# A change to a kernel

A Trainium2 kernel in Tile. Each change is traced through the code before it is run; then its result is given, and at the end why.

## The inputs

From the reference program:

~~~python
D_MODEL = 1024
BATCH = 1
SEQ = 1024
DEPTH = 2
CHUNK = 64
Q_BLOCK = 128
N_MIXERS = 2
N_HEADS = 16
HEAD_DIM = 64
D_ATT = N_HEADS * HEAD_DIM
SSM_GROUP = 16
D_SSM = D_MODEL
N_GROUPS = D_SSM // SSM_GROUP
STATE = 64
_FF_RAW = -(-8 * D_MODEL // 3)
D_FF = -(-_FF_RAW // 256) * 256
N_FOX = (DEPTH + 1) // 2
N_S5 = DEPTH // 2
EPS = 1e-6
DT_MIN = 1e-3
DT_MAX = 1e-1
kernel_name = 'hybrid_fox_s5_sandwich_trunk'
~~~

The reference program's inputs, by name, type and shape:

~~~text
x: float32 [1, 1024, 1024]
fox_w_in: float32 [1, 1024, 4112]
fox_b_f: float32 [1, 16]
fox_q_gain: float32 [1, 64]
fox_k_gain: float32 [1, 64]
fox_w_out: float32 [1, 1024, 1024]
s5_w_in: float32 [1, 1024, 1024]
s5_log_dt: float32 [1, 64]
s5_lam_re: float32 [1, 64, 64]
s5_lam_im: float32 [1, 64, 64]
s5_b_re: float32 [1, 64, 64, 16]
s5_b_im: float32 [1, 64, 64, 16]
s5_c_re: float32 [1, 64, 16, 64]
s5_c_im: float32 [1, 64, 16, 64]
s5_d: float32 [1, 1024]
s5_w_glu: float32 [1, 1024, 1024]
s5_w_out: float32 [1, 1024, 1024]
mix_pre_gain: float32 [2, 1024]
mix_post_gain: float32 [2, 1024]
ffn_pre_gain: float32 [2, 1024]
ffn_post_gain: float32 [2, 1024]
ffn_w_gate: float32 [2, 1024, 2816]
ffn_w_up: float32 [2, 1024, 2816]
ffn_w_down: float32 [2, 2816, 1024]
~~~

## The kernel

This version passes the check below. Parts that the changes do not touch are left out, as marked.

~~~python
import math
from contextlib import ExitStack, nullcontext
import concourse.bass as bass
import concourse.tile as tile
from concourse import mybir
from concourse.masks import make_identity
from concourse._compat import with_exitstack
F32 = mybir.dt.float32
F32R = mybir.dt.float32r
AF = mybir.ActivationFunctionType
ALU = mybir.AluOpType
P = 128
D = 1024
NT = 8
NH = 16
HD = 64
FF = 2816
NF = FF // P
EPS = 1e-6
NEG = -1e30
NPG = 38
LNEXP = 'natural_log_exp_and_others'
MAGIC = 1.5 * 2.0 ** 23
PROJ = (0, 1)
AHEAD = 30
GP = 0
AX = 1.0
LAG = 8
PTB = (2,)
PVB = (3,)
def f32(ap):
    return ap.bitcast(F32)
class Rings:
    def __init__(self, tc, pool, n):
        self.pool, self.n, self.uid, self.r = pool, n, 0, {}
    def set(self, **rings):
        for k, v in rings.items():
            self.r[k] = [list(v), 0]
    def widen(self, ring, pg):
        l, k = self.r[ring][0], self.r[ring][1] % len(self.r[ring][0])
        self.set(**{ring: l[k:k + 1] + [pg] + l[k + 1:] + l[:k]})
    def __call__(self, ring, shape=(P, D), dt=F32):
        r = self.r[ring]
        pg = r[0][r[1] % len(r[0])]
        r[1] += 1
        self.uid += 1
        return self.pool.tile(list(shape), dt, tag=f"p{pg}", name=f"{ring}_{self.uid}")
class Half:
    def __init__(self, parts, hf):
        self.t, self.c = parts, slice(hf * 512, hf * 512 + 512)
    def __getitem__(self, i):
        return self.t[i[1] // 4][:, i[1] % 4, self.c]
class Operands:
    def __init__(self, T):
        self.T, self.F = T, {}
        self.tiles = {n: T.hp.tile([P, 2, 4, 512], F32R, tag="H", name=T.nm(n)) for n in ("B11", "B21", "B22", "T1")}
    def hold(self, n, i):
        if (n, i) not in self.F:
            self.F[n, i] = self.T.R("hold", (P, 4, 256))
        return self.F[n, i]
    def split(self, n, c, src):
        nc, t = self.T.nc, self.tiles[n]
        nc.scalar.copy(t[:, 0, :, c], src)
        nc.vector.tensor_sub(t[:, 1, :, c], src, f32(t[:, 0, :, c]))
    def put(self, xn, tb, banks):
        T, nc = self.T, self.T.nc
        V = nc.vector
        c, h, ch = slice(tb % 4 * P, tb % 4 * P + P), tb % 4 // 2, slice(tb % 2 * P, tb % 2 * P + P)
        ps = []
        for k0 in (0, 4):
# ... lines 71 to 84 left out
    def late(self, n):
        V, F = self.T.nc.vector, self.F
        pages = [[self.T.R("ops", (P, 2, 512), F32R) for _ in range(2)] for _ in range(2)]
        self.tiles[n] = pages
        for h in range(2):
# ... lines 90 to 94 left out
            for kh in range(2):
                s, c = src[:, 2 * kh:2 * kh + 2], slice(h * 256, h * 256 + 256)
                hi, lo = pages[0][kh][:, :, c], pages[1][kh][:, :, c]
                self.T.nc.scalar.copy(hi, s)
                V.tensor_sub(lo, s, f32(hi))
    def __call__(self, n, k):
        t = self.tiles[n]
        if isinstance(t, list):
            return t[0][k // 2][:, k % 2], t[1][k // 2][:, k % 2]
        return t[:, 0, k], t[:, 1, k]
def weave(*streams):
    st = [[g, 0.0, max(t, 1e-6)] for g, t in streams]
    while st:
        s = min(st, key=lambda e: e[1] / e[2])
        try:
            s[1] += next(s[0])
        except StopIteration:
            st.remove(s)
def run(g):
    for _ in g:
        pass
def chain(*gs):
    for g in gs:
        yield from g
class Trunk:
    def __init__(self, ctx, tc, A, out):
        self.tc, self.nc, self.A, self.out = tc, tc.nc, A, out
        nc = self.nc
        mk = lambda name, bufs, **k: ctx.enter_context(tc.tile_pool(name=name, bufs=bufs, **k))
        self.cst = mk("cst", 1)
        self.hp = mk("hp", 4)
        self.pp = mk("pp", 1)
        self.sm = mk("sm", 4)
        self.sq = mk("sq", 1)
        self.ps = mk("ps", 1, space=bass.MemoryType.PSUM).tile([P, 8 * 512], F32, name="ps")
        self.nS, self.slots = 0, (0, 2)
        self.dr = mk("dr", 1, space=bass.MemoryType.DRAM)
        self.uid = 0
        self.R = Rings(tc, self.pp, NPG)
        self.R.set(raw=[0, 1, 2], wh=[3, 4], wl=[5, 6])
        self.B = {}
        c = self.cst
        self.ident = c.tile([P, P], F32, name="ident")
        make_identity(nc, self.ident)
        nc.scalar.preload_act_table_set("sqrt_and_others")
        self.eps = c.tile([P, 1], F32, name="eps")
        nc.vector.memset(self.eps, EPS)
        self.one = c.tile([P, 1], F32, name="one")
        nc.vector.memset(self.one, 1.0)
        self.lsub, self.proj = nc.vector, PROJ
        self.W, self.loaded, self.cut, self.taken, self.done = [], [], [], 0, {None}
    def nm(self, s):
        self.uid += 1
        return f"{s}{self.uid}"
    def S(self, name, shape=(P, D)):
        self.nS += 1
        return self.bank(self.slots[self.nS % len(self.slots)], 2, shape)
    def bank(self, i, n, shape):
        m = 1
        for x in shape[1:]:
            m *= x
        ps = self.ps[:, i * 512:i * 512 + m]
        if len(shape) == 3:
            ps = ps.rearrange("p (a b) -> p a b", b=shape[2])
        elif len(shape) == 4:
            ps = ps.rearrange("p (a b c) -> p a b c", b=shape[2], c=shape[3])
        return ps
    def pb(self, ring, shape=(P, 512)):
        r = self.B.setdefault(ring, [0])
        bank = ring[r[0] % len(ring)]
        r[0] += 1
        return self.bank(4 + bank, 1, shape)
    def small(self, name, shape=(P, 1)):
        return self.sm.tile(list(shape), F32, tag=name, name=self.nm(name))
    def dram(self, name, shape):
        return self.dr.tile(list(shape), F32, tag=name, name=name)
    def bcast(self, v, n, parts=P):
        return bass.AP(tensor=v.tensor, offset=v.offset, ap=[[0, parts], [1, n]])
    def plan(self, *items):
        self.W += items
    def _load(self, i):
        if i < len(self.W) and i == len(self.loaded) and self.W[i][3] in self.done:
            src, shape = self.W[i][:2]
            raw = self.R(self.W[i][5] if len(self.W[i]) > 5 else "raw", shape)
            self.sp = self.nc.sync.dma_start(raw, src)
            self.loaded.append(raw)
    def _cut(self, i):
        if i < len(self.W) and i == len(self.cut) and self.W[i][4] in self.done:
            self._load(i)
            src, shape, rings = self.W[i][:3]
            raw = self.loaded[i]
            if rings is None:
                self.cut.append(raw)
                return
            if callable(rings):
                self.cut.append(rings(raw))
            else:
                h, l = self.R(rings[0], shape, F32R), self.R(rings[1], shape, F32R)
                self.split(h, l, raw)
                self.cut.append((h, l))
            self._load(i + 1)
            self._load(i + 2)
    def split(self, h, l, src):
        with self.tc.high_priority(-100):
            self.nc.scalar.copy(h, src)
            self.lsub.tensor_sub(l, src, f32(h))
    def take(self, ahead=1):
        i = self.taken
        self.taken += 1
        for j in range(i, i + 1 + ahead):
            self._cut(j)
        return self.cut[i]
    def cols(self, W, col):
        return (W[:, col:col + P].rearrange("(k p) n -> p k n", p=P), (P, 8, P), ("wh", "wl"), None, None)
    def rows(self, W, row, rings):
        return (W[row:row + P, :], (P, D), rings, None, None)
    def mm3(self, ps, lh, ll, rh, rl, start, stop):
        mm = self.nc.tensor.matmul
        mm(ps, lh, rh, start=start, stop=False)
        mm(ps, lh, rl, start=False, stop=False)
        mm(ps, ll, rh, start=False, stop=stop)
    def fm(self, ps, w, hT, half, step=4):
        wh, wl = w
        h, l = hT[half]
        for k in range(8):
            self.mm3(ps, wh[:, k, :], wl[:, k, :], h[:, k, :], l[:, k, :], k == 0, k == 7)
            if k % step == step - 1:
                yield 0.65 * step
    def new_hT(self):
        return [tuple(self.hp.tile([P, 8, 512], F32R, tag="H", name=self.nm("hT")) for _ in range(2))
                for _ in range(2)]
    def rstd(self, src, junk, part=None, out=None):
        nc = self.nc
        V = nc.vector
        ss = self.small("ss")
        s = slice(0 if part is None else 512, D)
        nc.scalar.activation(junk[:, s], src[:, s], AF.Square, accum_out=ss)
        if part is not None:
# ... lines 233 to 235 left out
        v, t, rr = self.small("vv"), self.small("tt"), self.small("rr") if out is None else out
        V.tensor_scalar(v, ss, -0.5 / D, -0.5 * EPS, op0=ALU.mult, op1=ALU.add)
        V.reciprocal(rr, rt)
        V.scalar_tensor_tensor(t, rr, v, rr, op0=ALU.mult, op1=ALU.mult)
        V.scalar_tensor_tensor(rr, t, 1.5, rr, op0=ALU.add, op1=ALU.mult)
        return rr
    def norm(self, src, gain, out, pool=False):
        nc = self.nc
        rr = self.rstd(src, out)
        if pool:
            nc.gpsimd.tensor_mul(out, src, gain)
            self.poolop = nc.gpsimd.tensor_scalar(out, out, rr, 1.0, op0=ALU.mult, op1=ALU.mult)
        else:
            nc.vector.scalar_tensor_tensor(out, src, rr, gain, op0=ALU.mult, op1=ALU.mult)
    def to_fm(self, xn, hl, banks):
        nc = self.nc
        for k0 in (0, 4):
            ps = self.pb(banks, (P, 4, P))
            for k in range(4):
                nc.tensor.transpose(ps[:, k, :], xn[:, (k0 + k) * P:(k0 + k + 1) * P], self.ident)
            h, l = hl(k0)
            nc.scalar.copy(h, ps)
            nc.vector.tensor_sub(l, ps, f32(h))
    def hT_dst(self, hT, tb):
        h, l = hT[tb // 4]
        c = (tb % 4) * P
        return lambda k0: (h[:, k0:k0 + 4, c:c + P], l[:, k0:k0 + 4, c:c + P])
    def gain(self, ring, v):
        g = self.R(ring)
        self.nc.sync.dma_start(g, self.bcast(v, D))
        return g
    def fox_setup(self):
        nc, A, c = self.nc, self.A, self.cst
        self.bones = c.tile([P, P], F32R, name="bones")
# ... lines 270 to 272 left out
        self.cmask = c.tile([P, P], F32, name="cmask")
# ... lines 274 to 277 left out
        for nm_, s in (("fox_q_gain", HD ** -0.5), ("fox_k_gain", 1.0)):
            t = c.tile([P, 1], F32, name=nm_ + "c")
# ... lines 280 to 285 left out
        self.bf = c.tile([NH, 1], F32, name="bf")
# ... lines 287 to 289 left out
        raw = self.R("wr", (P, 8, NH))
# ... lines 291 to 296 left out
        nc, R = self.nc, self.R
# ... lines 298 to 300 left out
        for hf in range(2):
# ... lines 302 to 313 left out
    def forget_sum(self):
        nc = self.nc
        z, t1, ones = self.fgt
        nc.scalar.activation(t1, z, AF.Abs)
        nc.scalar.activation(t1, t1, AF.Exp, scale=-1.0)
        nc.scalar.activation(t1, t1, AF.Ln, bias=self.one[0:NH])
        nc.vector.tensor_scalar_mul(z, z, -1.0)
        nc.vector.scalar_tensor_tensor(t1, z, 0.0, t1, op0=ALU.max, op1=ALU.add)
        nc.vector.tensor_tensor_scan(z, ones, t1, 0.0, op0=ALU.mult, op1=ALU.add)
        nc.sync.dma_start(self.negc, z)
    def qk_proj(self, w, hT, hf, st):
        nc = self.nc
        if "p" not in st:
            st["p"] = [self.R(f"p{i}", dt=F32R) for i in st["pages"]]
        ps = self.pb(self.proj)
        yield from self.fm(ps, w, hT, hf)
        X, Y = st[hf] = self.R("pt", (P, 2, 512)), self.R("pt", (P, 2, 512), F32R)
        with self.tc.high_priority(AHEAD):
            nc.scalar.activation(X[:, 0], ps, AF.Square)
            nc.vector.tensor_copy(X[:, 1], ps)
        nc.scalar.copy(Y[:, 0], X[:, 0])
        nc.vector.tensor_sub(Y[:, 1], X[:, 0], f32(Y[:, 0]))
    def qk_norm(self, which, hf, st):
        nc = self.nc
        X, Y = st[hf]
        p2 = self.pb(self.proj)
# ... lines 340 to 365 left out
        def tr(hf):
            p2 = self.pb(self.proj, (P, 4, 2, HD))
            for i in range(4):
                tb = hf * 4 + i
                nc.tensor.transpose(p2[:, i].rearrange("p a b -> p (a b)"), vf[:, tb * P:tb * P + P], self.ident)
            nc.scalar.copy(vt[hf][:, :, :, 0:HD], p2)
            nc.vector.tensor_sub(vt[hf][:, :, :, HD:P], p2, f32(vt[hf][:, :, :, 0:HD]))
        for hf in range(2):
# ... lines 374 to 425 left out
        for hf in range(2):
# ... lines 427 to 442 left out
        def load_bias(h):
            An[h] = self.R("An")
            nc.sync.dma_start(An[h], self.bcast(self.negc[h:h + 1, :], D))
# ... lines 446 to 524 left out
        self.R.set(pt=list(range(25, 29)))
        att = self.attend(c, o)
        held = [next(att)]
        def until(hp):
            while held and held[0][1] <= hp:
                yield held[0][0]
                held.clear()
                for x in att:
                    held.append(x)
                    break
# ... lines 535 to 544 left out
    def pre_out(self, n):
        self.wo_pre = []
        for _ in range(n):
            self.wo_pre.append(self.take())
            yield 2.0
    def out_proj(self, xload, gpost, gpre, x_d, order=range(8), ops=None):
        nc, R = self.nc, self.R
# ... lines 552 to 557 left out
        def after(tb, ps):
            x, y = R("x"), R("y")
            nc.sync.dma_start(x, xload(tb))
            self.norm(ps, g1, y)
            nc.vector.tensor_add(x, x, y)
            nc.sync.dma_start(x_d[:, tb, :], x)
            y = R("y")
            self.norm(x, g2, y)
            return y
        def turn(t, y):
            if ops:
                ops.put(y, t, (0, 1, 2, 3))
            else:
                self.to_fm(y, self.hT_dst(hT, t), (0, 1, 2, 3))
        pend = []
        for tb in order:
# ... lines 574 to 584 left out
    def ffn_plan(self, i, g_d, extra=()):
        A = self.A
# ... lines 587 to 594 left out
        def rows(r):
            return (Wd[r * P:r * P + P, :], (P, D), None, None, None)
        def sums(first, second):
            def cut(raw):
                b = self.cut[-1]
                t, h, l = self.R("t"), self.R("wdh", sh, F32R), self.R("wdl", sh, F32R)
                if second:
                    V.tensor_sub(t[:, hi], b[:, hi], b[:, lo])
                    V.tensor_sub(t[:, lo], raw[:, hi], t[:, hi])
                    V.tensor_sub(t[:, hi], raw[:, lo], t[:, lo])
                else:
                    V.tensor_sub(t[:, lo], raw, b[:, hi])
                    V.tensor_sub(t[:, hi], b[:, hi], b[:, lo])
                self.split(h, l, t.rearrange("p (a c) -> p a c", a=2))
                return h, l
            return cut
        def ga(x, k0=None):
            src = g_d[x][k0].rearrange("p (a c) -> p a c", a=2) if x < 3 else g_d[3][k0:min(k0 + 2, n)].rearrange("k p c -> p k c")
            m = src.shape[1]
            self.plan((src, (P, m, 512), ("gh", "gl"), None, None, "gr"))
# ... lines 615 to 627 left out
    def gate_up(self, B, g_d, beside=iter(()), when=lambda p, s: False):
        nc, R = self.nc, self.R
        V = nc.vector
        n = NF // 2
        raws, S, E, Z, U = {}, {}, {}, {}, {}
        def load(p, m):
            if p < n:
                raws[p, m] = [self.take(0) for _ in range(2)]
        def split(ring, names, key, src):
            if ring == "a2":
                t = R("a2", (P, 2, 4, P), F32R)
                h, l = t[:, 0], t[:, 1]
            else:
                h, l = R("ah", (P, 8, P), F32R), R("al", (P, 8, P), F32R)
            nc.scalar.copy(h, src)
            V.tensor_sub(l, src, f32(h))
            for i, x in enumerate(names):
                s = slice(4 * i, 4 * i + 4)
                E[key + (x,)] = h[:, s], l[:, s]
        def e1(p, m):
            split("a", ("A11", "A12"), (p, m), raws[p, m][0])
        def sa(p, m):
            r1, r2 = raws[p, m]
            t = S[p, m] = R("S", (P, 8, P))
            V.tensor_add(t[:, 0:4], r2[:, 0:4], r2[:, 4:8])
            V.tensor_sub(t[:, 4:8], t[:, 0:4], r1[:, 0:4])
            split("a", ("S1", "S2"), (p, m), t)
        def sb(p, m):
            t, r2 = raws[p, m]
            V.tensor_sub(t[:, 0:4], t[:, 0:4], r2[:, 0:4])
            V.tensor_sub(t[:, 4:8], t[:, 4:8], S.pop((p, m))[:, 4:8])
            split("a", ("S3", "S4"), (p, m), t)
        def e4(p, m):
            split("a2", ("A22",), (p, m), raws.pop((p, m))[1][:, 4:8])
        def mm(p, m, a, b, bank, start):
            h, l = E.pop((p, m, a))
            for k in range(4):
                bh, bl = B(b, k)
                for i, (x, y) in enumerate(((h, bh), (h, bl), (l, bh))):
                    nc.tensor.matmul(bank, x[:, k], y, start=start and k == i == 0, stop=True, skip_group_check=True)
# ... lines 668 to 679 left out
        for p in range(n):
            bank = {(x, m): self.bank(i + m, 1, (P, 512)) for x, i in (("X", p % 2 * 2), ("Y", 4), ("Z", 6)) for m in (0, 1)}
            z = [[R(r) for _ in range(2)] for r in ("s", "up")]
            def silu(m, x, src=None):
                if not m:
                    nc.scalar.activation(x, x if src is None else src, AF.Silu)
            def times(i, c, by=None):
                s, u = z[0][i][:, c], z[1][i][:, c]
                V.tensor_mul(s, s, u if by is None else by)
            for s in range(14):
# ... lines 690 to 692 left out
                X, Y, Q = (bank[i, m] for i in "XYZ")
# ... lines 694 to 742 left out
    def down(self, finish, begin=lambda tb, m: None, beside=iter(()), steps=((),) * 4, extra=0, last=3):
        nc, R = self.nc, self.R
        V = nc.vector
        n = NF // 2
        lo, hi = slice(0, 512), slice(512, 1024)
        m = {tb: R("m") for tb in (4, 5, 6, 7, 0, 1, 2, 3)}
        X, Y = ([self.bank(2 * tb + i, 1, (P, 512)) for tb in range(4)] for i in (0, 1))
        def mm(bank, g, w, j, tb, start):
            t = slice(tb * P, tb * P + P)
            for i, (x, y) in enumerate(((g[0], w[0]), (g[0], w[1]), (g[1], w[0]))):
                nc.tensor.matmul(bank, x[:, j, t], y[:, j], start=start and i == 0, stop=True, skip_group_check=True)
        for ph in range(3):
            for p in range(n):
                g = self.take()
                if ph:
                    self.take()
                w = self.take()
                for tb in range(4):
                    mm(X[tb], g, w, 0, tb, p == ph == 0)
                    mm(Y[tb], g, w, 1, tb, p == 0)
                if ph == 2 and p < extra:
                    self.take()
                if p in steps[ph]:
                    next(beside, None)
            with self.tc.high_priority(AHEAD):
                for tb in range(4):
                    a, b = m[tb], m[4 + tb]
                    if ph == 0:
                        nc.scalar.copy(a[:, lo], X[tb])
                        V.tensor_add(a[:, lo], a[:, lo], Y[tb])
                    elif ph == 1:
                        nc.scalar.copy(a[:, hi], X[tb])
                        V.tensor_copy(b[:, lo], Y[tb])
                    else:
                        nc.scalar.copy(b[:, hi], Y[tb])
                        V.tensor_add(b[:, lo], b[:, lo], X[tb])
                        V.tensor_add(b[:, hi], b[:, hi], X[tb])
        for tb in range(4, 8):
            finish(tb, m[tb])
        js = list(range((n + 1) // 2))
        for i, grp in enumerate([[j] for j in js[:-last]] + [js[-last:]]):
            ops = [(self.take(), self.take()) for j in grp]
            if i in steps[3]:
                next(beside, None)
            for tb in range(4):
                for j, (g, w) in zip(grp, ops):
                    for k in range(min(2, n - 2 * j)):
                        mm(Y[tb], g, w, k, tb, False)
                if len(grp) > 1:
                    with self.tc.high_priority(AHEAD):
                        V.tensor_add(m[tb][:, hi], m[tb][:, hi], Y[tb])
                    finish(tb, m[tb])
            if i == 0:
                for tb in range(4):
                    begin(tb, m[tb])
        run(beside)
    def exp(self, x, out, tmp):
        V = self.nc.vector
# ... lines 801 to 816 left out
    def s5_small(self):
        nc, A, c, R = self.nc, self.A, self.cst, self.R
        V = nc.vector
# ... lines 820 to 822 left out
        def tmp2():
            cnt[0] += 1
            return rw[:, cnt[0] - 1, 0:2]
# ... lines 826 to 840 left out
        def tmp():
            used[0] += 1
            return w[:, used[0] - 1]
        L = [tmp() for _ in range(4)]
# ... lines 845 to 852 left out
        m8 = self.m8 = c.tile([P, 32], F32, name="m8")
# ... lines 854 to 857 left out
        hpi = c.tile([P, 1], F32, name="hpi")
# ... lines 859 to 892 left out
        def powers(X, top):
            n = 1
            while n < top:
                c_ = min(n, top - n)
                self.cmul(X[:, 0, n + 1:n + 1 + c_], X[:, 1, n + 1:n + 1 + c_], X[:, 0, 1:1 + c_], X[:, 1, 1:1 + c_],
                          X[:, 0, n:n + 1].to_broadcast([P, c_, 32]), X[:, 1, n:n + 1].to_broadcast([P, c_, 32]),
                          kk[:, 0, :c_], kk[:, 1, :c_])
                n += c_
# ... lines 901 to 906 left out
        z = self.z = c.tile([P, 2, 32], F32, name="z5")
# ... lines 908 to 920 left out
    def cmul(self, ore, oim, xr, xi, yr, yi, k1, k2):
        tt = self.nc.vector.tensor_tensor
        tt(k1, xr, yr, op=ALU.mult)
        tt(k2, xi, yi, op=ALU.mult)
        tt(ore, k1, k2, op=ALU.subtract)
        tt(k1, xr, yi, op=ALU.mult)
        tt(k2, xi, yr, op=ALU.mult)
        tt(oim, k1, k2, op=ALU.add)
    def s5_params(self):
        nc, A, R = self.nc, self.A, self.R
# ... lines 931 to 935 left out
        nc.vector.tensor_scalar_mul(braw[:, 1], braw[:, 1], -1.0)
        self.bb = R("bb", (P, 2, 32, 16))
        zr, zi = (self.z[:, i, :, None].to_broadcast([P, 32, 16]) for i in range(2))
        self.cmul(self.bb[:, 0], self.bb[:, 1], braw[:, 0], braw[:, 1], zr, zi, kk[:, 0], kk[:, 1])
        craw = [R(f"s5w{i}", (P, 8, 2, HD)) for i in range(2)]
        for i, k in enumerate(("s5_c_re", "s5_c_im")):
            for d in range(2):
                nc.sync.dma_start(craw[i][:, :, d], A[k][0].rearrange("(t g) c p -> (g c) t p", g=8))
        self.cc = R("cc", (P, 2, 32, 16))
        for i in range(2):
            yield
# ... lines 947 to 949 left out
            for d in range(2):
                r = slice(d * 64, d * 64 + 64)
                nc.scalar.copy(self.cc[r, i].rearrange("p (t a) c -> p t a c", t=8),
                               ps[r].rearrange("p t (a b c) -> p t a b c", b=2, c=16)[:, :, :, d])
        yield
        self.T_d, self.rot_d, self.cp_d = (self.dram(n, [8, P, D]) for n in ("T_d", "rot_d", "cp_d"))
        self.KT_d = self.dram("KT_d", [8, 16, D])
        sh, G = (P, 4, 8, 16), nc.gpsimd
        half = [slice(i * 64, i * 64 + 64) for i in range(2)]
        def finish(ch, bp):
            ps = self.S("psT", (P, 4, 2, P))
            for q in range(4):
                for i in range(2):
                    nc.tensor.transpose(ps[:, q, i], bp[:, i, q].rearrange("p j c -> p (j c)"), self.ident)
            T = R("s5w1", (P, D))
            nc.scalar.copy(T, ps.rearrange("p a b c -> p (a b c)"))
            nc.sync.dma_start(self.T_d[ch], T)
        bp = None
        for ch in range(8):
            if ch:
                finish(ch - 1, bp)
            pr = slice(4 * ch, 4 * ch + 4)
            cp, kg = R("s5w0", (P, 4, 2, 8, 16)), R("s5w1", (P, 2, 4, 8, 16))
            for i, op in enumerate((ALU.add, ALU.subtract)):
                G.tensor_tensor(kg[:, 0], self.coef(self.cc, i, pr), self.pwr(0, 0, pr), op=ALU.mult)
                G.tensor_tensor(kg[:, 1], self.coef(self.cc, 1 - i, pr), self.pwr(1, 0, pr), op=ALU.mult)
                for gi in range(2):
                    nc.scalar.copy(self.bs[half[i], :, gi], self.bb[half[gi], i, pr])
                    G.tensor_tensor(cp[half[i], :, gi], kg[half[gi], 0], kg[half[gi], 1], op=op)
            cp = cp.rearrange("p q g t c -> p q g (t c)")
            dd = self.dd
            v = A["s5_d"][0]
# ... lines 982 to 984 left out
            yield
            with self.tc.issue_after(self.sp.ins):
                nc.sync.dma_start(self.cp_d[ch], cp.rearrange("p q g n -> p (q g n)"))
            pk = self.S("psK", (P, 4, P))
            for q in range(4):
                for gi in range(2):
                    nc.tensor.matmul(pk[gi * 64:gi * 64 + 16, q], self.bs[:, q, gi], cp[:, q, gi], start=True, stop=True)
            KT = R("s5w1", (16, 4, 2, P))
            for gi in range(2):
                nc.scalar.copy(KT[:, :, gi], pk[gi * 64:gi * 64 + 16])
            KT = KT.rearrange("p q g n -> p (q g) n")
            G.tensor_add(KT[:, :, 0:16], KT[:, :, 0:16], dd)
            nc.sync.dma_start(self.KT_d[ch], KT.rearrange("p g n -> p (g n)"))
            bp, k = R("s5w0", (P, 2, 4, 8, 16)), R("s5w1", (P, 2, 4, 8, 16))
            self.prod(G, bp[:, 0], self.coef(self.bb, 0, pr), self.pwr(0, 1, pr), self.coef(self.bb, 1, pr),
                      self.pwr(1, 1, pr), ALU.subtract, k[:, 0])
            self.prod(G, bp[:, 1], self.coef(self.bb, 0, pr), self.pwr(1, 1, pr), self.coef(self.bb, 1, pr),
                      self.pwr(0, 1, pr), ALU.add, k[:, 1])
            yield
        finish(7, bp)
    def s5_rot(self):
        R, sh, V = self.R, (P, 4, 8, 16), self.nc.vector
        for ch in range(8):
            pr = slice(4 * ch, 4 * ch + 4)
            rot, k = R("s5w0", sh[:1] + (2,) + sh[1:]), R("s5w1", sh[:1] + (2,) + sh[1:])
            def e1(i):
                return self.R1[:, i, :, pr].rearrange("p n a -> p a n")[:, :, None, :].to_broadcast(sh)
            def e2(i):
                return self.R2[:, i, :, pr].rearrange("p n a -> p a n")[:, :, :, None].to_broadcast(sh)
            self.prod(V, rot[:, 0], e1(0), e2(0), e1(1), e2(1), ALU.subtract, k[:, 0])
            self.prod(V, rot[:, 1], e1(0), e2(1), e1(1), e2(0), ALU.add, k[:, 1])
            yield
            with self.tc.issue_after(self.sp.ins):
                self.nc.sync.dma_start(self.rot_d[ch], rot.rearrange("p i a b c -> p (i a b c)"))
    def pwr(self, i, o, pr):
        return self.pw[:, i, o:o + 8, pr].rearrange("p n a -> p a n")[:, :, :, None].to_broadcast((P, 4, 8, 16))
    def coef(self, X, i, pr):
        return X[:, i, pr, None, :].to_broadcast((P, 4, 8, 16))
    def prod(self, eng, out, x1, y1, x2, y2, op, k):
        eng.tensor_tensor(out, x1, y1, op=ALU.mult)
        eng.tensor_tensor(k, x2, y2, op=ALU.mult)
        eng.tensor_tensor(out, out, k, op=op)
    def s5_tables(self, ch):
        R, dma = self.R, self.nc.sync.dma_start
        T, rot = R("T", (P, 4, 2, P)), R("rot", (P, 2, 4, P))
        dma(T.rearrange("p a b c -> p (a b c)"), self.T_d[ch])
        dma(rot.rearrange("p a b c -> p (a b c)"), self.rot_d[ch])
        self.tab[ch] = [T, rot]
        yield
        cp = R("cp", (P, 4, 2, P))
        dma(cp.rearrange("p a b c -> p (a b c)"), self.cp_d[ch])
        self.tab[ch].append(cp)
        if ch < 3:
            self.M.append(R("M", (P, 8, P)))
            self.nc.gpsimd.memset(self.M[ch], 0.0)
        M, KT = self.M[ch % 3], self.KT_d[ch].rearrange("p (g n) -> p g n", n=P)
        for j in range(8):
            s = 7 - j
            dma(M[j * 16:j * 16 + 16, :, s * 16:], KT[:, :, 0:P - s * 16])
    def s5_states(self, ch):
        nc, R = self.nc, self.R
        V = nc.vector
        T, rot = self.tab[ch][:2]
        cs, sn = rot[:, 0], rot[:, 1]
        ps = self.S("psu", (P, 8, P))
        with self.in_turn():
# ... lines 1051 to 1055 left out
        E = [self.pb((0, 1), (P, 4, P)) for _ in range(2)]
        with self.in_turn():
            for q in range(4):
                for gi in range(2):
                    r = slice(gi * 64, gi * 64 + 64)
                    for i in range(2):
                        self.pe = nc.tensor.matmul(E[i][r, q], T[:, q, i, r], u[:, 2 * q + gi], start=True, stop=True)
        yield 3.4
        Z, k = R("Z", (P, 2, 4, P)), R("k", (P, 2, 4, P))
# ... lines 1065 to 1076 left out
        S = R("S5", (P, 4, 2, P))
        V.memset(S[:, :, :, 0:1], 0.0)
        a, b_ = slice(0, P - 1), slice(1, P)
        for i, op in enumerate((ALU.subtract, ALU.add)):
            W = R("W", (P, 2, 4, P))
            V.tensor_mul(W[:, 0, :, a], cs[:, :, a], k[:, i, :, a])
            V.tensor_mul(W[:, 1, :, a], sn[:, :, a], k[:, 1 - i, :, a])
            for gi in range(2):
                r, r2 = slice(i * 64, i * 64 + 64), slice(gi * 64, gi * 64 + 64)
                nc.gpsimd.tensor_tensor(S[r, :, gi, b_], W[r2, 0, :, a], W[r2, 1, :, a], op=op)
        self.st[ch] = u, S
        yield 0.1
    def in_turn(self):
        return self.tc.issue_after(self.pe.ins) if self.pe else nullcontext()
    def s5_out(self, ch, yT):
        nc, R = self.nc, self.R
        cp, M = self.tab[ch][2], self.M[ch % 3]
        u, S = self.st[ch]
        Y = R("Y", (P, 8, P))
        py = [self.pb((2, 3), (P, 4, P)) for _ in range(2)]
        for gi in range(2):
            with self.in_turn():
                for q in range(4):
                    nc.tensor.matmul(py[gi][:, q], u[:, 2 * q + gi], M[:, 2 * q + gi], start=True, stop=False)
                    self.pe = nc.tensor.matmul(py[gi][:, q], S[:, q, gi], cp[:, q, gi], start=False, stop=True)
            nc.scalar.activation(Y.rearrange("p t (q g c) -> p g q t c", g=2, c=16)[:, gi],
                                 py[gi].rearrange("p q (t c) -> p q t c", c=16), AF.Gelu_apprx_tanh)
            yield 2.6
        yield 0.1
        ps = self.S("psY", (P, 8, P))
        with self.in_turn():
            for t in range(8):
                self.pe = nc.tensor.transpose(ps[:, t], Y[:, t], self.ident)
        for hf in range(2):
            h, l = yT[hf]
            src = ps[:, hf * 4:hf * 4 + 4].rearrange("p a b -> p (a b)")
            nc.scalar.copy(h[:, ch], src)
            self.last = nc.vector.tensor_sub(l[:, ch], src, f32(h[:, ch]))
        yield 0.9
    def s5_w_in_cut(self, k):
        def cut(raw):
            if k == 0:
                self.wi5 = self.new_hT()
            for hf in range(2):
                h, l = self.wi5[hf]
                s = raw[:, hf * 512:hf * 512 + 512]
                self.nc.scalar.copy(h[:, k], s)
                self.nc.gpsimd.tensor_sub(l[:, k], s, f32(h[:, k]))
        return cut
    def s5_in(self, tb, x, rr):
        nc = self.nc
        h, l = self.R("ih", (P, 8, P), F32R), self.R("il", (P, 8, P), F32R)
        for k0 in (0, 4):
            ps = self.pb((0, 1, 2, 3), (P, 4, P))
            for k in range(4):
                nc.tensor.transpose(ps[:, k], x[:, (k0 + k) * P:(k0 + k + 1) * P], self.ident)
            for k in range(4):
                g = self.g5[:, k0 + k:k0 + k + 1]
                nc.scalar.activation(h[:, k0 + k], ps[:, k], AF.Copy, scale=g)
            for k in range(4):
                g = self.g5[:, k0 + k:k0 + k + 1]
                nc.vector.scalar_tensor_tensor(l[:, k0 + k], ps[:, k], g, f32(h[:, k0 + k]), op0=ALU.mult,
                                               op1=ALU.subtract)
        for hf in range(2):
            wh, wl = self.wi5[hf]
            pu = self.bank(2 * hf + tb % 2, 1, (P, 512))
            for k in range(8):
                self.mm3(pu, h[:, k], l[:, k], wh[:, k], wl[:, k], k == 0, k == 7)
            for c in range(4):
                u, p = self.U[4 * hf + c][:, :, 7 - tb], pu[:, c * P:c * P + P].rearrange("p (g c) -> p g c", c=16)
                if c % 2:
                    nc.scalar.activation(u, p, AF.Copy, scale=rr)
                else:
                    nc.vector.tensor_scalar_mul(u, p, rr)
            yield
    def s5_mix(self, fill):
        parts = [], []
        yT = [tuple(Half(p, hf) for p in parts) for hf in range(2)]
        st = {ch: self.s5_states(ch) for ch in range(2)}
        self.slots = (0,)
        def step(d, ch, n=1):
            for _ in range(n):
                if ch in d:
                    next(d[ch], None)
        tab = {ch: self.s5_tables(ch) for ch in range(1, 8)}
        def fills(n):
            for _ in range(n):
                next(fill, None)
        step(st, 0, 3)
        fills(1)
        step(tab, 1)
        fills(1)
        step(tab, 1)
        step(st, 0, 8)
        step(st, 1, 2)
        for ch in range(8):
            if ch in (0, 2):
                for p in parts:
                    p.append(self.hp.tile([P, 4, D], F32R, tag="H", name=self.nm("yT")))
            out = self.s5_out(ch, yT)
            step(st, ch + 1)
            if ch == 7:
                with self.in_turn():
                    next(gl)
            if ch == 0:
                fills(1)
                step(tab, 2)
                fills(1)
                step(tab, 2)
            next(out)
            if ch == 2:
                run(fill)
                self.slots = (0, 2)
            if ch + 2 < 8:
                st[ch + 2] = self.s5_states(ch + 2)
                step(st, ch + 2)
            next(out)
            step(tab, ch + 3)
            step(st, ch + 1)
            if ch == 1:
                fills(2)
            if ch == 2:
                self.R.set(raw=[23, 24])
                self.done.add("glu")
                self._load(self.taken)
                self._load(self.taken + 1)
            if ch == 5:
                gl = self.glu_start(yT)
                next(gl)
            step(st, ch + 2)
            step(st, ch + 1)
            next(out, None)
            next(out, None)
            step(tab, ch + 3)
        return yT
    def glu_start(self, yT):
        self.R.set(wh=[19, 20], wl=[21, 22])
        self.glu0 = {}
        def start(f, ps):
            w = self.take(1 - f)
            self.glu0[f] = [(p, self.fm(p, w, yT, hf, 2)) for hf, p in enumerate(ps)]
            for _ in range(2):
                for p, g in self.glu0[f]:
                    next(g)
        ps = self.S("pglu", (P, 2, 512))
        self.slots = (2 - self.slots[self.nS % 2],)
        start(0, [ps[:, 0], ps[:, 1]])
        yield
        for p, g in self.glu0[0]:
            next(g)
        start(1, [self.pb((0, 1)) for _ in range(2)])
        yield
    def glu(self, yT, gs_d):
        nc, R = self.nc, self.R
        self.slots = (0, 2)
        R.set(wh=[4, 3], wl=[6, 5])
        self.wo_pre = []
        for f in range(8):
            w = self.take() if f not in self.glu0 else None
            gt = R("gt" if f < 7 else "gtk")
            if f >= 1:
                self.wo_pre.append(self.take())
            for hf in range(2):
                s = slice(hf * 512, hf * 512 + 512)
                ps, g = self.glu0[f][hf] if f in self.glu0 else (self.pb((0, 1, 2, 3)), None)
                run(g or self.fm(ps, w, yT, hf))
                sg = R("sg5", (P, 512))
                nc.scalar.activation(sg, ps, AF.Sigmoid)
                h, l = yT[hf]
                with self.tc.issue_after(self.last.ins):
                    nc.vector.tensor_add(gt[:, s], f32(h[:, f]), f32(l[:, f]))
                nc.vector.tensor_mul(gt[:, s], gt[:, s], sg)
            if f < 7:
                nc.sync.dma_start(gs_d[f * P:f * P + P, :], gt)
                if f == 6:
                    self.done.add("gs6")
            else:
                self.lastk = gt.rearrange("p (a b) -> p a b", b=P)
        self.done.add("gs")
@with_exitstack
def trunk(ctx: ExitStack, tc: tile.TileContext, A, out):
    T = Trunk(ctx, tc, A, out)
    nc, R = T.nc, T.R
# ... lines 1260 to 1264 left out
    def wo(W, k):
        return T.rows(W, k * P, ("woh", "wol"))
    def act_plan(src, name, order=range(8)):
        def cut(tb):
            def f(raw):
                h, l = R("wh", (P, 8, P), F32R), R("wl", (P, 8, P), F32R)
                T.split(h[:, 0:7], l[:, 0:7], raw)
                T.split(h[:, 7], l[:, 7], T.lastk[:, tb])
                return h, l
            return f
        return [(src[0:7 * P, tb * P:tb * P + P].rearrange("(k p) n -> p k n", p=P), (P, 7, P), cut(tb), name + "6",
                  name) for tb in order]
    for hp in range(8):
        if hp == 0:
            T.plan(*(T.cols(Wi, j * D) for j in range(3)))
        it = [[T.cols(Wi, j * D + (hp + 1) * P) for j in (1, 0, 2)]] if hp < 7 else []
        if hp:
            it.insert(GP, [T.cols(Wi, 3 * D + (hp - 1) * P)])
        for x in it:
            T.plan(*x)
    turns = (0, 4, 1, 5, 2, 6, 3, 7)
    act = act_plan(og_d, "og", turns)
    wos = [wo(A["fox_w_out"][0], k) for k in range(8)]
    T.plan(*wos[:4], T.cols(Wi, 3 * D + 7 * P), act[0], *wos[4:], *act[1:])
    g_d = [[T.dram(f"g{i}{x}_d", [NF // 2, P, D if x < 3 else 512]) for x in range(4)] for i in range(2)]
    T.ffn_plan(0, g_d[0], [T.rows(A["s5_w_in"][0], k * P, T.s5_w_in_cut(k)) for k in range(8)])
    for f in range(8):
        T.plan(T.cols(A["s5_w_glu"][0], f * P)[:3] + (("glu",) * 2 if f == 0 else (None,) * 2))
        if f >= 1:
            T.plan(wo(A["s5_w_out"][0], f - 1))
    act = act_plan(gs_d, "gs", turns)
    T.plan(act[0], wo(A["s5_w_out"][0], 7), *act[1:])
    T.ffn_plan(1, g_d[1])
    OUTR = dict(woh=rg(7, 15), wol=rg(15, 23), x=[23, 24], y=[25, 26, 27], gn=[28, 29, 30])
    OUT0 = dict(x=[23, 24], y=[25, 26, 27],
                gn=[21, 22], ogk=[32])
    R.set(pw=[29], R1=[30], R2=[31], s5t0=[34], s5t1=[32], s5t2=[33], s5w0=[28], s5w1=[32], fx=[4, 17], fj=[6],
          ih=[7, 13, 14, 17, 27, 19, 21, 23], il=[10, 16, 15, 18, 3, 20, 22, 24], U=[8, 9, 11, 12, 0, 1, 2, 5], bb=[34],
          cc=[33], cp=[34, 13, 17], T=[33, 7, 14], M=[30, 16, 18], rot=[29, 10, 15], u=[25, 8, 9], Z=[4], k=[6],
          S5=[26, 11, 3], Y=[27], W=[28, 32], gt=[31, 32], sg5=[33], gtk=[34])
    R.set(**{f"p{i}": [i] for i in [*range(7, 15), 35]}, vt=rg(15, 19), pth=rg(19, 22), ptl=rg(22, 25), pt=rg(25, 29) + [23, 24], An=[29, 30], Pt=[31, 32],
          o=[33, 34], x=[15, 16, 17, 18, 22, 13], y=[30, 12, 14], gn=[33], wf=[34], wr=[32], fg=[19, 20, 21])
    x0 = A["x"][0]
    hT = T.new_hT()
    g0 = []
    def first_norm(tbs, banks):
        for tb in tbs:
            T.norm(xs[tb], g0[0], ys[tb], tb % 2 == 1)
            T.to_fm(ys[tb], T.hT_dst(hT, tb), banks)
            yield 1.0
    xs, ys = {}, {}
    for tb in range(8):
        xs[tb], ys[tb] = R("x"), R("y")
        nc.sync.dma_start(xs[tb], x0[tb * P:tb * P + P, :])
        if tb == 0:
            g0.append(T.gain("gn", A["mix_pre_gain"][0]))
        if tb == 3:
            T._load(0)
            T._load(1)
    T.fox_setup()
    run(first_norm(range(0, 4), (0, 1, 2, 3)))
    T.fox(hT, og_d, first_norm(range(4, 8), (2, 3)), OUT0)
    xr = x0.rearrange("(p b) d -> p b d", b=8)
    R.set(hold=[28, 30, 31, 34, 36, 37], t1=[20])
    B = T.out_proj(lambda tb: xr[:, tb, :], A["mix_post_gain"][0], A["ffn_pre_gain"][0], x1_d, turns, Operands(T))
    orr = out[0].rearrange("(p b) d -> p b d", b=8)
    gp = []
    ys = {}
    def fin0(tb, m):
        if not gp:
            gp.append(T.gain("s", A["ffn_post_gain"][0]))
        x = R("fx")
        nc.sync.dma_start(x, x1_d[:, tb, :])
        rr = T.rstd(m, R("fj"))
        nc.vector.scalar_tensor_tensor(m, m, rr, gp[0], op0=ALU.mult, op1=ALU.mult)
        nc.vector.tensor_add(m, x, m)
        nc.sync.dma_start(x2_d[:, tb, :], m)
        ys[tb] = m, T.rstd(m, R("fj"), out=T.rr5[:, tb:tb + 1])
    R.widen("raw", 14)
    R.set(ops=rg(7, 14) + [19] + rg(15, 19), ah=[3, 4, 20], al=[5, 6, 21], a2=[36, 37], S=[23, 24], s=[25, 26, 27],
          up=[22, 35], gr=[7, 8])
    T.slots = (4,)
    first = {0: (8, 10, 12), 1: (5, 6, 8, 9, 10, 12)}
    T.gate_up(B, g_d[0], T.s5_params(), lambda p, s: s in first.get(p, (5, 12)))
    T.slots = (0, 2)
    R.set(t=[15, 16], gh=[9, 37, 3], gl=[10, 36, 18], wdh=[11, 12, 35], wdl=[13, 5, 29], m=rg(19, 27), s=[27])
    T.down(fin0, beside=T.s5_rot(), steps=((0, 1, 3, 4, 6, 7), (), (2, 5, 8), ()), extra=8)
    T.U = [R("U", (P, 8, 8, 16)) for _ in range(8)]
    T.tab, T.st, T.M, T.pe = {}, {}, [], None
    ins = [T.s5_in(tb, *ys[tb]) for tb in (4, 5, 6, 7, 0, 1, 2, 3)]
    run(T.s5_tables(0))
    for tb in range(8):
        next(ins[tb])
        if tb >= LAG:
            next(ins[tb - LAG])
    yT = T.s5_mix(next(i) for i in ins[8 - LAG:])
    R.set(raw=[0, 1, 2], **OUTR)
    T.glu(yT, gs_d)
    R.set(hold=[31, 32, 33, 35, 36, 37], t1=[30])
    B = T.out_proj(lambda tb: x2_d[:, tb, :], A["mix_post_gain"][1], A["ffn_pre_gain"][1], x3_d, turns, Operands(T))
    R.widen("raw", 14)
    R.set(ops=rg(7, 14) + [19] + rg(15, 19), ah=[3, 4, 20], al=[5, 6, 21], a2=[22, 28], S=[23, 24, 25], s=[26, 27, 29],
          up=[30, 34, 31], gr=[32, 33])
    T.gate_up(B, g_d[1])
    R.set(t=[15, 16], gh=[35, 36, 37], gl=[7, 8, 9], wdh=rg(10, 13) + [17],
          wdl=[13, 18, 21, 34], m=rg(22, 30), x=[3, 4, 20, 19], y=[5, 6], y4=[5, 6, 15, 16], j=[31], s=[30])
    gp1, part = [], {}
    def begin1(tb, m):
        y, sp = R("y4"), T.sq.tile([P, 1], F32, tag=f"sq{tb}", name=T.nm("sq"))
        nc.gpsimd.tensor_mul(y[:, 0:512], m[:, 0:512], gp1[0][:, 0:512])
        nc.scalar.activation(R("j")[:, 0:512], m[:, 0:512], AF.Square, accum_out=sp)
        x = R("x")
        nc.sync.dma_start(x, x3_d[:, tb, :])
        part[tb] = x, y, sp
    def fin1(tb, m):
        if not gp1:
            gp1.append(T.gain("s", A["ffn_post_gain"][1]))
        x, y, sp = part.get(tb) or (R("x"), R("y"), None)
        if sp is None:
            nc.sync.dma_start(x, x3_d[:, tb, :])
        c = slice(0 if sp is None else 512, D)
        (nc.vector if tb == 3 else nc.gpsimd).tensor_mul(y[:, c], m[:, c], gp1[0][:, c])
        rr = T.rstd(m, R("j"), sp)
        for s in (slice(0, 512), slice(512, D)) if tb == 3 else (slice(0, D),):
            nc.vector.scalar_tensor_tensor(x[:, s], y[:, s], rr, x[:, s], op0=ALU.mult, op1=ALU.add)
            nc.sync.dma_start(orr[:, tb, s], x[:, s])
    T.down(fin1, begin1)
_INS = ['x', 'fox_w_in', 'fox_b_f', 'fox_q_gain', 'fox_k_gain', 'fox_w_out', 's5_w_in', 's5_log_dt', 's5_lam_re',
        's5_lam_im', 's5_b_re', 's5_b_im', 's5_c_re', 's5_c_im', 's5_d', 's5_w_glu', 's5_w_out', 'mix_pre_gain',
        'mix_post_gain', 'ffn_pre_gain', 'ffn_post_gain', 'ffn_w_gate', 'ffn_w_up', 'ffn_w_down']
_OUTS = [((1, 1024, 1024), 'float32')]
def kernel(**inputs):
# ... lines 1397 to 1403 left out
    for name in _INS:
        a = _np.ascontiguousarray(inputs[name])
        arrays[f"in_{name}_dram"] = a
        args[name] = nc.dram_tensor(f"in_{name}_dram", a.shape, _mybir.dt.from_np(a.dtype), kind="ExternalInput").ap()
    outs = []
    for i, (shape, dtype) in enumerate(_OUTS):
        dt = _mybir.dt.from_np(_np.dtype(dtype))
        outs.append(nc.dram_tensor(f"out_{i}_dram", shape, dt, kind="ExternalOutput").ap())
# ... lines 1412 to 1416 left out
~~~

## The check

Each version is built for the chip and then run in the instruction-level simulator with its race detector on. The run must end, and the outputs must be finite and agree with the reference within bounds. A version can fail by a data race, a semaphore race, a deadlock, NaN or inf, wrong values, a read of memory that it has not written, or a refusal by the build. The simulator fills memory that was never written with NaN and refuses most reads of bytes that still belong to an earlier tile. Tile gives a tile its slot at its first write; tiles of one tag take their slots in the order in which the code first writes them, while other ready work may be reordered; a deadlock over slots is found when the kernel is built.

## Change 1, to the kernel above

~~~diff
--- before.py
+++ after.py
@@ -25,7 +25,6 @@
 AHEAD = 30
 GP = 0
 AX = 1.0
-LAG = 8
 PTB = (2,)
 PVB = (3,)
 def f32(ap):
@@ -1123,7 +1122,7 @@
                 self.nc.scalar.copy(h[:, k], s)
                 self.nc.gpsimd.tensor_sub(l[:, k], s, f32(h[:, k]))
         return cut
-    def s5_in(self, tb, x, rr):
+    def s5_in(self, tb, x, rr, cuts):
         nc = self.nc
         h, l = self.R("ih", (P, 8, P), F32R), self.R("il", (P, 8, P), F32R)
         for k0 in (0, 4):
@@ -1137,13 +1136,14 @@
                 g = self.g5[:, k0 + k:k0 + k + 1]
                 nc.vector.scalar_tensor_tensor(l[:, k0 + k], ps[:, k], g, f32(h[:, k0 + k]), op0=ALU.mult,
                                                op1=ALU.subtract)
-        for hf in range(2):
-            wh, wl = self.wi5[hf]
-            pu = self.bank(2 * hf + tb % 2, 1, (P, 512))
+        for a, b in zip(cuts, cuts[1:]):
+            wh, wl = self.wi5[a // 512]
+            s = slice(a % 512, a % 512 + b - a)
+            pu = self.bank(2 * (a > 0) + tb % 2, 1, (P, b - a))
             for k in range(8):
-                self.mm3(pu, h[:, k], l[:, k], wh[:, k], wl[:, k], k == 0, k == 7)
-            for c in range(4):
-                u, p = self.U[4 * hf + c][:, :, 7 - tb], pu[:, c * P:c * P + P].rearrange("p (g c) -> p g c", c=16)
+                self.mm3(pu, h[:, k], l[:, k], wh[:, k, s], wl[:, k, s], k == 0, k == 7)
+            for c in range(a // P, b // P):
+                u, p = self.U[c][:, :, 7 - tb], pu[:, c * P - a:c * P - a + P].rearrange("p (g c) -> p g c", c=16)
                 if c % 2:
                     nc.scalar.activation(u, p, AF.Copy, scale=rr)
                 else:
@@ -1165,8 +1165,9 @@
         step(st, 0, 3)
         fills(1)
         step(tab, 1)
-        fills(1)
+        fills(2)
         step(tab, 1)
+        fills(2)
         step(st, 0, 8)
         step(st, 1, 2)
         for ch in range(8):
@@ -1185,6 +1186,8 @@
                 step(tab, 2)
             next(out)
             if ch == 2:
+                fills(2)
+            if ch == 4:
                 run(fill)
                 self.slots = (0, 2)
             if ch + 2 < 8:
@@ -1193,10 +1196,10 @@
             next(out)
             step(tab, ch + 3)
             step(st, ch + 1)
-            if ch == 1:
-                fills(2)
+            if ch in (1, 2, 3):
+                fills((3, 1, 2)[ch - 1])
             if ch == 2:
-                self.R.set(raw=[23, 24])
+                self.R.set(raw=[17, 12])
                 self.done.add("glu")
                 self._load(self.taken)
                 self._load(self.taken + 1)
@@ -1299,9 +1302,9 @@
     OUT0 = dict(x=[23, 24], y=[25, 26, 27],
                 gn=[21, 22], ogk=[32])
     R.set(pw=[29], R1=[30], R2=[31], s5t0=[34], s5t1=[32], s5t2=[33], s5w0=[28], s5w1=[32], fx=[4, 17], fj=[6],
-          ih=[7, 13, 14, 17, 27, 19, 21, 23], il=[10, 16, 15, 18, 3, 20, 22, 24], U=[8, 9, 11, 12, 0, 1, 2, 5], bb=[34],
-          cc=[33], cp=[34, 13, 17], T=[33, 7, 14], M=[30, 16, 18], rot=[29, 10, 15], u=[25, 8, 9], Z=[4], k=[6],
-          S5=[26, 11, 3], Y=[27], W=[28, 32], gt=[31, 32], sg5=[33], gtk=[34])
+          ih=[7, 13, 14, 17, 27, 19, 21, 23], il=[16, 10, 18, 15, 3, 20, 22, 24], U=[8, 9, 11, 12, 0, 1, 2, 5], bb=[34],
+          cc=[33], cp=[34, 37, 14], T=[33, 35, 13], M=[30, 16, 18], rot=[29, 36, 10], u=[25, 8, 9], Z=[4], k=[6],
+          S5=[26, 11, 15], Y=[7], W=[28, 32], gt=[31, 32], sg5=[33], gtk=[34])
     R.set(**{f"p{i}": [i] for i in [*range(7, 15), 35]}, vt=rg(15, 19), pth=rg(19, 22), ptl=rg(22, 25), pt=rg(25, 29) + [23, 24], An=[29, 30], Pt=[31, 32],
           o=[33, 34], x=[15, 16, 17, 18, 22, 13], y=[30, 12, 14], gn=[33], wf=[34], wr=[32], fg=[19, 20, 21])
     x0 = A["x"][0]
@@ -1351,13 +1354,11 @@
     T.down(fin0, beside=T.s5_rot(), steps=((0, 1, 3, 4, 6, 7), (), (2, 5, 8), ()), extra=8)
     T.U = [R("U", (P, 8, 8, 16)) for _ in range(8)]
     T.tab, T.st, T.M, T.pe = {}, {}, [], None
-    ins = [T.s5_in(tb, *ys[tb]) for tb in (4, 5, 6, 7, 0, 1, 2, 3)]
+    ins = {tb: T.s5_in(tb, *ys[tb], (0, 512, 1024) if tb > 3 else (0, 256, 512, 768, 1024)) for tb in range(8)}
     run(T.s5_tables(0))
-    for tb in range(8):
+    for tb in (4, 5, 6, 7, 0, 1, 2, 3):
         next(ins[tb])
-        if tb >= LAG:
-            next(ins[tb - LAG])
-    yT = T.s5_mix(next(i) for i in ins[8 - LAG:])
+    yT = T.s5_mix(next(ins[tb]) for tb in (4, 0, 1, 2, 3, 5, 6, 7, 0, 1, 2, 3, 0, 1, 2, 3))
     R.set(raw=[0, 1, 2], **OUTR)
     T.glu(yT, gs_d)
     R.set(hold=[31, 32, 33, 35, 36, 37], t1=[30])
~~~

### Trace

1. Hunks in order.
- `LAG` is removed.
- `s5_in` takes `cuts`. It loops over column ranges, slices `wh[:, k, s]`, uses bank `2 * (a > 0) + tb % 2` with width `b - a`, and writes `self.U[c]`.
- `s5_mix` has new fill counts, and `run(fill)` with `self.slots = (0, 2)` moves from ch 2 to ch 4. The ring becomes `raw=[17, 12]`.
- The rings il, cp, T, rot, S5 and Y get new pages.
- `ins` is now a dict, four s5_in calls are quartered, and the fill order is a 16-entry tuple.

2. Index arithmetic in `s5_in`. For cuts (0, 512, 1024): a=0 gives wi5[0], s=0:512, c=0..3, and a=512 gives wi5[1], s=0:512, c=4..7. For quarters: a=256 gives wi5[0], s=256:512, c=2,3, where `c * P - a` is 0 then 128. a=768 gives wi5[1], s=256:512, c=6,7. Every pu slice lies inside its width, and U[c] equals the old U[4*hf+c]. The call `s5_in(tb, *ys[tb], cuts)` receives m and rr from `fin0`, which sets ys for all eight tb.

3. Does any generator run out inside the generator expression, which would raise an error? tb 4..7 yield twice: one initial call and one entry in the tuple. tb 0..3 yield four times: one initial call and three entries (0,1,2,3 occurs three times). The counts match exactly.

4. Is each U[c] complete before its reader? The initial round gives U0..U3 from tb 4..7 and U0, U1 from tb 0..3. Fill 1 is tb 4 (U4..7), fills 2-5 are tb 0..3 (U2, U3), fills 6-8 are tb 5,6,7 (U4..7), fills 9-12 are U4, U5 and fills 13-16 are U6, U7.
Running totals in `s5_mix`: 1, 3, 5 before the ch loop; ch 0 reaches 6 and then 7; ch 1 adds 3 to reach 10. At ch 2, `fills(2)` reaches 12 and a later one reaches 13. ch 3 adds 2 to reach 15, and ch 4 runs the last.
st[2] starts in ch 0 (7 done, U2 full). st[3] starts in ch 1. st[4] starts in ch 2 after the 12th fill, which completes U4. st[5] starts in ch 3. st[6] starts in ch 4 after `run(fill)`, and st[7] in ch 5. Each reader follows its last writer. The s5_states lines that read U are left out; a read can come no earlier than that generator's first step.

5. Last uses of the operand pages. First calls still run in the order 4,5,6,7,0,1,2,3, so ih/il are tb4 7/16, tb5 13/10, tb6 14/18, tb7 17/15, tb0 27/3, tb1 19/20, tb2 21/22, tb3 23/24. They are last read at fills 1, 6, 7, 8, 13, 14, 15 and 16. The sources m are pages 19..26 for tb 4,5,6,7,0,1,2,3. tb1 overwrites 19/20 (m of tb4, tb5), tb2 overwrites 21/22 (tb6, tb7) and tb3 overwrites 23/24 (tb0, tb1). All of these have been transposed by then.

6. Are table pages written while a fill still needs them? Table 1 takes T 35 and rot 36, then cp 37 and M 16. Page 16 was tb4's il, free after fill 1. Table 2's first step comes at total 6: T 13 and rot 10, tb5's pair, just released. Its second step comes at total 7: cp 14 and M 18, tb6's pages, just released. Tables 4 and 7 reuse 35/36/37, and table 5 reuses 13/10/14, one full ring turn later. Pages 35-37 served wdh, gh and gl in `T.down`, before this point; `hold` takes them only after `T.glu`.

7. Y on page 7: tb4's ih ended at fill 1, before the first s5_out. The next owner of page 7 is a woh tile in `glu`, after `s5_mix` returns.

8. S5's third page is 15, first written late in st[2]. Is fill 8 (tb7) earlier in the code? The memset's step number depends on omitted yields, so it could lie before the `fills` of ch 1. In the old version page 3 belonged to tb0, the fifth fill, which ran as the first of `fills(2)` in ch 1 at this same line. Fill 8 is now the first of `fills(3)` there. The order of release and reuse against st[2]'s steps is therefore the same, and the hidden yields cannot alter it. In the other direction, S5 of ch 2 is 15 and of ch 5 is 15; nothing else takes page 15 until wol.

9. `raw=[17, 12]` at ch 2. Page 17 is tb7's ih, finished at fill 8. Page 12 is U[3]: could it still be waiting for its reader? st[3] takes its first and second steps in ch 1, and two more in ch 2 before this point. The E matmuls of the printed second part already read u, not U. U[3]'s last writer was fill 5. Loads alternate 17, 12, 17, 12: glu0, glu1, wo0, glu2, the last two in glu_start, each following the cut that read the previous tile on its page. In `glu`, wo0 is cut at f=1 and glu2 at f=2. wol reaches 17 at wo2 (f=3) and woh reaches 12 at wo5 (f=6). No tile waits on a later reader.

10. wh/wl pages 19..22 are first taken in ch 5, after fill 16 in ch 4. Page 3 is next used as wh in `glu`.

11. H slots. The two yT tiles of ch 0 need two of wi5's four slots. wi5[0] is last read at fill 5, before the loop. The second pair is created at ch 2, while wi5[1] lives until fill 16. A slot is given at first write, and `Half` selects parts[1] only from ch 4 on. That first write follows the fourth `next` on s5_out(4), while `run(fill)` follows the first one. No cycle.

12. PSUM. Fills all have a > 0, so they use banks 2 and 3. S stays on banks 0 and 1 while `slots=(0,)`, now through ch 3. The step pattern of ch 2 and 3 matches that of ch 0 and 1, which already shared slot 0 between psu and psY. pb uses banks 4..7. glu_start needs two slots at ch 5, and they are restored at ch 4. A 256-column group's start clears the bits of its whole bank, as the Trainium skill's PSUM page states; the bank's preceding group has already stopped, and no second group is open there, so no sum is lost.

13. Forecast: no fault was found. The riskiest new access is the glu load into page 12, which was U[3]; it is closed by `step(st, ch + 2)` in ch 1, which runs st[3]'s reading step. Next is S5 on page 15, closed by fill 8 standing where tb0's fill stood. The change should pass, with some residue for the omitted lines of s5_states.

Verdict before the run: it passes the check (chance of passing: 88 in 100).

### Result

The version passed the check. It also gave the right result on a Trainium2 chip.

## Why change 1 passed

A near version deadlocked:

~~~text
DeadlockException: Deadlock detected!
Tile wol_1490_14615 (needed by I-14617, InstTensorTensor from kernel.py::199) is waiting for a slot of tag 'p15' of pool 'pp' (bufs=1); all of that tag's slots are held by raw_1471_14393.
Tile x_1575_15355 (needed by I-15357, InstDMACopy from kernel.py::559) is waiting for a slot of tag 'p23' of pool 'pp' (bufs=1); all of that tag's slots are held by x_1559_15150.
Tile x_1581_15455 (needed by I-15457, InstDMACopy from kernel.py::559) is waiting for a slot of tag 'p24' of pool 'pp' (bufs=1); all of that tag's slots are held by x_1567_15252.
[cut]
~~~

From that version to this one:

~~~diff
--- before.py
+++ after.py
@@ -1200,5 +1200,5 @@
                 fills((3, 1, 2)[ch - 1])
             if ch == 2:
-                self.R.set(raw=[15, 12])
+                self.R.set(raw=[17, 12])
                 self.done.add("glu")
                 self._load(self.taken)
@@ -1304,6 +1304,6 @@
     R.set(pw=[29], R1=[30], R2=[31], s5t0=[34], s5t1=[32], s5t2=[33], s5w0=[28], s5w1=[32], fx=[4, 17], fj=[6],
           ih=[7, 13, 14, 17, 27, 19, 21, 23], il=[16, 10, 18, 15, 3, 20, 22, 24], U=[8, 9, 11, 12, 0, 1, 2, 5], bb=[34],
-          cc=[33], cp=[34, 37, 13], T=[33, 35, 14], M=[30, 16, 18], rot=[29, 36, 10], u=[25, 8, 9], Z=[4], k=[6],
-          S5=[26, 11, 17], Y=[7], W=[28, 32], gt=[31, 32], sg5=[33], gtk=[34])
+          cc=[33], cp=[34, 37, 14], T=[33, 35, 13], M=[30, 16, 18], rot=[29, 36, 10], u=[25, 8, 9], Z=[4], k=[6],
+          S5=[26, 11, 15], Y=[7], W=[28, 32], gt=[31, 32], sg5=[33], gtk=[34])
     R.set(**{f"p{i}": [i] for i in [*range(7, 15), 35]}, vt=rg(15, 19), pth=rg(19, 22), ptl=rg(22, 25), pt=rg(25, 29) + [23, 24], An=[29, 30], Pt=[31, 32],
           o=[33, 34], x=[15, 16, 17, 18, 22, 13], y=[30, 12, 14], gn=[33], wf=[34], wr=[32], fg=[19, 20, 21])
~~~

The likeliest place to break is the page holding the third raw tile loaded for the GLU phase. The plan runs glu0, glu1, wo0, glu2. At ch 2, two `_load` calls put glu0 on 17 and glu1 on 12. The cuts in `glu_start` then load wo0 on 17 and glu2 on 12. `R.set(raw=[0, 1, 2], **OUTR)` moves only later loads.

In `glu`, wo0 is cut at f=1. Its destinations are the first entries of `woh=rg(7, 15)` and `wol=rg(15, 23)`, pages 7 and 15. With `raw=[17, 12]` the source is on neither, so `self.lsub.tensor_sub(l, src, f32(h))` can run and free 17 before wol reaches it with wo2.

With `raw=[15, 12]`, wo0's raw tile is on 15. The subtraction must read that tile and write wol on the same `bufs=1` page, so it waits for a release that only its own read permits. The message says this: wol waits for `p15`, held by `raw_1471_14393`, needed by an `InstTensorTensor`. The waits for `p23` and `p24` are likely downstream. The one-slot rule comes from the code and the message.

The swap also moves S5's third page from 17 to 15, so S5 does not share a page with raw. Raw on 17 with S5 still on 17 was not run.

The trace in hindsight. The forecast was right. Step 9 decided it: it placed wo0's raw tile on 17 and found wol reaching 17 only at wo2. It did not state wo0's own wol page, 15, which is where the near version locked.

One part of step 9 is false: "glu2 at f=2". At f=1, `self.take()` has `ahead=1`, so it cuts wo0 and also the next item, glu2; f=2 only takes it. The conclusion stands, since page 12 is freed earlier.

Steps 4 and 8 leaned on left-out lines of `s5_states`, as did step 9 for U[3]'s reader. The build and run settle those doubts for this version.

To carry over. When raw staging pages change before a ring is reset, list every tile already loaded under the old ring, and check that none lies on the page its own split will write as output, since with `bufs=1` that instruction waits on itself.
